# Trunk of feed-forward, forgetting-attention and gated-recurrence layers with RMS normalisation

A Trainium2 kernel in raw Bass, and a series of changes to it. Each change is traced through the code, then its result is given.

The activations `x` stay in SBUF as 8 tiles of 128 by 512, and the kernel takes them through feed-forward stages (`ffn`), an attention stage (`fox`) and a recurrent stage (`lru`). Weights stream as numbered units through two `w_raw` slots; the Activation engine rounds each unit into `w_hi`, the Vector engine puts the remainder into `w_lo`, and the Tensor engine forms each product from three matmuls in `mm3`. For each norm but the last the Activation engine writes `xg_hi` and the Vector engine makes `xg_lo`; for every norm the Activation engine squares the tile into one half of `sq` and the Vector engine adds the half into `ssq`. Each engine has its own instruction queue. Counting semaphores such as `unit_ready`, `unit_done`, `pair_free` and `x_new` order every hand-over between the queues, and several also order steps within one queue.

## The inputs

The reference program's inputs, by name, type and shape:

~~~text
x: float32 [1, 512, 1024]
ffn1_norm: float32 [2, 1024]
ffn1_w_gu: float32 [2, 1024, 5632]
ffn1_w_down: float32 [2, 2816, 1024]
mix_norm: float32 [2, 1024]
ffn2_norm: float32 [2, 1024]
ffn2_w_gu: float32 [2, 1024, 5632]
ffn2_w_down: float32 [2, 2816, 1024]
fox_w_in: float32 [1, 1024, 3088]
fox_b_f: float32 [1, 16]
fox_w_out: float32 [1, 1024, 1024]
lru_w_in: float32 [1, 1024, 2560]
lru_conv_w: float32 [1, 4, 1280]
lru_conv_b: float32 [1, 1280]
lru_w_a: float32 [1, 16, 80, 80]
lru_b_a: float32 [1, 1280]
lru_w_i: float32 [1, 16, 80, 80]
lru_b_i: float32 [1, 1280]
lru_lambda: float32 [1, 1280]
lru_w_out: float32 [1, 1280, 1024]
final_norm: float32 [1024]
~~~

## The kernel

This version passes the check below. Parts that the changes do not touch are left out, as marked.

~~~python
from contextlib import ExitStack
import numpy as np
import concourse.bass as bass
from concourse import mybir
F32 = mybir.dt.float32
F32R = mybir.dt.float32r
ALU = mybir.AluOpType
ACT = mybir.ActivationFunctionType
AX = mybir.AxisListType
ts = bass.ts
P = 128
T = 512
D = 1024
DEPTH = 2
HEADS = 16
HEAD_DIM = D // HEADS
R = (4 * D // 3) // 128 * 128
LRU_BLOCKS = 16
LRU_BLOCK = R // LRU_BLOCKS
TAPS = 4
RG_C = 8.0
D_FF = (8 * D // 3 + 255) // 256 * 256
EPS = 1e-6
KD = D // P
KF = D_FF // P
KR = R // P
TT = T // P
HALF_F = KF // 2
N_FFN = 2 * DEPTH
N_NORMS = 3 * DEPTH + 1
MASKED = -1e30
GATE_HALF = 5
BAND = [[i for i in range(KR)
# ... lines 34 to 36 left out
GATE_BLOCKS = sum(len(BAND[m]) for m in range(GATE_HALF))
COL_GAIN = 0
COL_CONV_W = COL_GAIN + N_NORMS * KD
COL_CONV_B = COL_CONV_W + TAPS * KR
COL_B_A = COL_CONV_B + KR
COL_B_I = COL_B_A + KR
COL_LAMBDA = COL_B_I + KR
COL_B_F = COL_LAMBDA + KR
N_PARAMS = COL_B_F + 1
PAIR = 2 * KD * P
DOWN = HALF_F * P
STREAM = [
# ... lines 49 to 56 left out
BASE, COLS, UNIT_COLS = {}, {}, []
# ... lines 58 to 60 left out
N_UNITS = len(UNIT_COLS)
# ... lines 62 to 66 left out
FREED = {"gu0": 0, "qk": KF, "gu1": KF + KD, "gu2": 2 * KF + KD, "gu3": 3 * KF + KD}
def build_trunk(nc, x_t, params, gu, down, qk, f_w, v_w, fox_out, rec, gates, gate_br, lru_out, out_t):
    ctx = ExitStack()
    with ctx:
        base = (nc.sbuf_base + 31) // 32 * 32
        nc_room = nc.sbuf_bytes_remaining
        ctx.enter_context(nc.sbuf_tensor("slab", [P, (nc.sbuf_bytes_remaining - 64) // 4], F32))
        end = [0]
        def place(at, name, cols, dt=F32, parts=P):
            return nc.alloc_sbuf_tensor_at(name, [parts, cols], dt, offset=base + 4 * at)
        def area(cols):
            at = end[0]
            end[0] = at + (cols + 7) // 8 * 8
            return at
        def sb(name, cols, dt=F32, parts=P):
            return place(area(cols), name, cols, dt, parts)
        def sem(name):
            return ctx.enter_context(nc.semaphore(name))
# ... lines 85 to 124 left out
        PROB_COLS = P * TT * (TT + 1) // 2
# ... lines 126 to 132 left out
        pt_lo = [place(xg_area + (2 * i + 1) * TT * T, f"pt_lo{i}", TT * T, F32R) for i in range(2)]
        f_pack = place(t_area, "f_pack", 4 * T, F32R, HEADS)
        head_tmp = place(sq_at, "head_tmp", 2 * T)
        fl_a = place(h_area + 2 * KD * T + TT * D, "fl_a", T, F32, HEADS)
        fl_b = place(h_area + 2 * KD * T + TT * D + T, "fl_b", T, F32, HEADS)
        fl_c = place(h_area + 2 * KD * T + TT * D + 2 * T, "fl_c", T, F32, HEADS)
        r_gate = place(h_area, "r_gate", KR * T)
        xc = place(h_area + KR * T, "xc", KR * T)
        xc_hi = place(h_area + 2 * KR * T, "xc_hi", KR * T, F32R)
        xc_lo = place(h_area + 3 * KR * T, "xc_lo", KR * T, F32R)
        q_lru = place(h_area + 2 * KR * T, "q_lru", KR * T)
        gt = place(h_area + 3 * KR * T, "gt", KR * T)
        rec_pad = [place(t_area + i * (T + 8), f"rec_pad{i}", T + TAPS - 1) for i in range(2)]
        den = place(t_area + 2 * (T + 8), "den", T)
        gi = [place(sq_at + i * T, f"gi{i}", T) for i in range(2)]
        ps = [ctx.enter_context(nc.psum_tensor(f"ps{b}", [P, T], F32)) for b in range(8)]
        BANK_DOWN, BANK_SSQ, BANK_TOK, BANK_F = 4, 6, 7, 5
        BANK_PT, BANK_O, BANK_GATE, BANK_V = 4, 6, 4, 4
        par_in = sem("par_in")
        x_in = sem("x_in")
        x_tile_in = [sem(f"x_tile_in{k}") for k in range(KD)]
        raw_in = [sem(f"raw_in{i}") for i in range(2)]
        hi_done = sem("hi_done")
        unit_ready = sem("unit_ready")
        unit_done = sem("unit_done")
        pair_free = sem("pair_free")
        x_new = sem("x_new")
        xg_hi_done = sem("xg_hi_done")
        xg_ready = sem("xg_ready")
        sq_done = sem("sq_done")
        ssq_added = sem("ssq_added")
        ssq_mm = sem("ssq_mm")
        sqrt_done = sem("sqrt_done")
        r_ready = sem("r_ready")
        ssq_zero = sem("ssq_zero")
        consts = sem("consts")
        consts_r = sem("consts_r")
        g_ready = sem("g_ready")
        u_ready = sem("u_ready")
        silu_done = sem("silu_done")
        h_made = sem("h_made")
        h_hi_done = sem("h_hi_done")
        h_ready = sem("h_ready")
        tok_mm = sem("tok_mm")
        tok_sqrt = sem("tok_sqrt")
        tok_ready = sem("tok_ready")
        f_step = sem("f_step")
        f_exp = sem("f_exp")
        f_packed = sem("f_packed")
        rows_in = [sem(f"rows_in{i}") for i in range(2)]
        v_raw_done = sem("v_raw_done")
        q_tmp = sem("q_tmp")
        k_tmp = sem("k_tmp")
        head_hi = sem("head_hi")
# ... lines 187 to 202 left out
        rec_ready = sem("rec_ready")
        conv_step = sem("conv_step")
        tap0_done = sem("tap0_done")
        xc_hi_done = sem("xc_hi_done")
# ... lines 207 to 212 left out
        q_step = sem("q_step")
        q_done = sem("q_done")
        root_done = sem("root_done")
        b_done = sem("b_done")
# ... lines 217 to 224 left out
        def gain(n, m):
            return par[:, bass.ds(m + (COL_GAIN + n * KD), 1)]
        def col(base, m):
            return par[:, base + m:base + m + 1]
        def f32(ap):
            return ap.bitcast(F32)
        def rolled(eng, n, body, first=0, last=0, unroll=2):
            for k in range(first):
                body(k, k % unroll)
            turns = (n - first - last) // unroll
            if turns > 0:
                with eng.Fori(0, turns) as i:
                    for s in range(unroll):
                        body(i * unroll + (first + s), (first + s) % unroll)
            for k in range(first + max(turns, 0) * unroll, n):
                body(k, k % unroll)
        def pair_of(h):
            return h // 2
        block = ctx.enter_context(nc.Block())
        @block.sync
        def _(sp_):
            sp_.dma_start(par[:], params).then_inc(par_in, 16)
            for k in range(KD // 2):
                sp_.dma_start(x[:, ts(k, T)], x_t[k]).then_inc(x_tile_in[k], 16)
            def load(dram, base, cols):
                def body(k, s):
                    u = k + base
                    slot = (base + s) % 2
                    if not (isinstance(u, int) and u < 2):
                        sp_.wait_ge(unit_ready, u - 1)
                    sp_.dma_start(w_raw[slot][:, 0:cols],
                                  dram[bass.ds(k, 1)].rearrange("a p n -> (a p) n")).then_inc(raw_in[slot], 16)
                return body
# ... lines 258 to 289 left out
            def rows(h, s):
                if h >= 2:
                    pool.wait_ge(scores_done, (h - 1) * TT)
                slots = head[s][:].rearrange("p (a b n) -> p a b n", a=2, b=2)
                src = f_pack[h:h + 1, :].rearrange("p (a n) -> p a n", a=4)
                pool.dma_start(slots[HEAD_DIM:HEAD_DIM + 1, :, 0, :], src[:, 0:2, :]).then_inc(rows_in[s], 16)
                pool.dma_start(slots[HEAD_DIM + 1:HEAD_DIM + 2, :, 1, :], src[:, 2:4, :]).then_inc(rows_in[s], 16)
# ... lines 297 to 299 left out
        def _(pe):
            def mm3(dst, a_hi, a_lo, b_hi, b_lo, start, stop):
                pe.matmul(dst, a_hi, b_hi, start=start, stop=False)
                pe.matmul(dst, a_hi, b_lo, start=False, stop=False)
                return pe.matmul(dst, a_lo, b_hi, start=False, stop=stop)
            def sum_squares(n):
                pe.wait_ge(ssq_added, KD * (n + 1))
                pe.matmul(ps[BANK_SSQ][:], ones[:], ssq[:], start=True, stop=True).then_inc(ssq_mm, 1)
            def pair_unit(base, pair_base, src_hi, src_lo, bank_free, ready=None, after_first=None):
# ... lines 309 to 325 left out
            def after_two(sem_, before, per_unit):
                def wait(j):
                    if not (isinstance(j, int) and j < 2):
                        pe.wait_ge(sem_, j * per_unit + (before - per_unit))
                return wait
            def xg_wait(n):
                return lambda k: pe.wait_ge(xg_ready, KD * n + k + 1)
            def ffn(f, n):
                gu_k, down_k = f"gu{f}", f"down{f}"
                later = after_two(pair_free, FREED[gu_k], 1)
                def bank_free(j):
                    if f == 1 and isinstance(j, int) and j < 2:
                        pe.wait_ge(x_new, KD * n - KD + KD - 2 + 2 * j)
                    later(j)
                rolled(pe, KF, pair_unit(BASE[gu_k], PAIR_BASE[gu_k], xg_hi, xg_lo, bank_free, xg_wait(n),
                                         lambda: sum_squares(n)), first=2)
                def down_tile(m, s):
# ... lines 343 to 358 left out
            def fox(n):
                def first_stats():
                    sum_squares(n)
                    for tt in range(TT):
                        last = pe.matmul(ps[BANK_TOK][:, tt:tt + 1], ssq[:, ts(tt, P)], ones[:, 0:1],
                                         start=True, stop=True)
                    last.then_inc(tok_mm, 1)
                rolled(pe, KD, pair_unit(BASE["qk"], PAIR_BASE["qk"], xg_hi, xg_lo,
                                         after_two(pair_free, FREED["qk"], 1), xg_wait(n), first_stats), first=2)
                u = BASE["f"]
                pe.wait_ge(unit_ready, u + 1)
# ... lines 370 to 373 left out
                for c in range(2):
                    for half in range(2):
# ... lines 376 to 381 left out
                        if c == 1 and half == 0:
                            pe.wait_ge(pair_free, FREED["qk"] + KD)
                        for kk in range(KD // 2):
                            k = half * (KD // 2) + kk
# ... lines 386 to 391 left out
                def scores(h, s, i):
# ... lines 393 to 399 left out
                    if isinstance(h, int) and h == 0:
                        pe.wait_ge(v_raw_done, 2 * TT)
                    else:
                        pe.wait_ge(exp_done, (h - 1) * TT + (i + 1))
# ... lines 404 to 409 left out
                def transposes(h, s, j):
                    b = s % 2
                    if j == 0:
                        pe.wait_ge(prob_ready, (h + 1) * TT)
                    pe.wait_ge(pt_ready, h * TT + (j + 1))
                    for i in range(j, TT):
                        at_ = P * (i * (i + 1) // 2 + j)
                        last = pe.transpose(ps[BANK_PT + j % 2][:, ts(i, P)], prob[b][:, at_:at_ + P], ident[:])
                    last.then_inc(pt_done, 1)
                def values(h, s, j):
                    b, vb = s % 2, (s // 2) % 2
                    if j == 0:
                        pe.wait_ge(v_ready, pair_of(h) + 1)
                        pe.wait_ge(o_ready, h + 1)
                    pe.wait_ge(pt_ready, h * TT + (j + 3))
                    dst = ps[BANK_O + b][:, j * P:T]
                    kk = slice(j * T + j * P, (j + 1) * T)
                    last = mm3(dst, v_hi[vb][:, ts(j, P)], v_lo[vb][:, ts(j, P)], pt_hi[b][:, kk], pt_lo[b][:, kk],
                               j == 0, j == TT - 1)
                    if j == TT - 1:
                        last.then_inc(pv_done, 1)
                def attend(h, s):
                    more = not (isinstance(h, int) and h == HEADS - 1)
                    for j in range(TT):
                        if more:
                            scores(h + 1, s + 1, j)
                        transposes(h, s, j)
                        if j >= 1:
                            values(h, s, j - 1)
                    values(h, s, TT - 1)
# ... lines 440 to 442 left out
                rolled(pe, KD // 2, pair_unit(BASE["fox_out"], PAIR_BASE["fox_out"], o_hi, o_lo,
                                              after_two(x_new, KD * n, 2),
                                              lambda k: pe.wait_ge(o_ready, 2 * (k + 1) + 2)), first=2)
            def lru(n):
                rolled(pe, KR // 2, pair_unit(BASE["rec"], PAIR_BASE["rec"], xg_hi, xg_lo, after_two(rec_ready, 0, 2),
                                              xg_wait(n), lambda: sum_squares(n)), first=2)
                g = 0
                for i in range(4):
# ... lines 451 to 453 left out
                    for m0 in range(GATE_HALF):
# ... lines 455 to 465 left out
                        g += 1
                rolled(pe, KR // 2, pair_unit(BASE["gate_br"], PAIR_BASE["gate_br"], xg_hi, xg_lo,
                                              after_two(gt_ready, 0, 2)), first=2)
                def out_tile(m, s):
                    u = m + BASE["lru_out"]
# ... lines 471 to 481 left out
                    last.then_inc(unit_done, 1)
                rolled(pe, KD, out_tile, first=2)
            pe.wait_ge(consts, 7)
            ffn(0, 0)
# ... lines 486 to 491 left out
        @block.scalar
        def _(act):
            for k in range(KD // 2, KD):
                act.dma_start(x[:, ts(k, T)], x_t[k]).then_inc(x_tile_in[k], 16)
            def hi_split(u, cols, slot):
                if isinstance(u, int):
                    if u >= N_UNITS:
                        return
                    cols = UNIT_COLS[u]
                act.wait_ge(raw_in[slot], u * 8 + (16 - 8 * slot))
                if not (isinstance(u, int) and u < 2):
                    act.wait_ge(unit_done, u - 1)
                act.activation(w_hi[slot][:, 0:cols], w_raw[slot][:, 0:cols], ACT.Copy).then_inc(hi_done, 1)
            def x_tile(n, m, s):
                c = m + KD * n
                if not (isinstance(c, int) and c < 2):
                    act.wait_ge(ssq_added, c - 1)
                act.wait_ge(x_new, m + (KD * (n - 1) + 1))
                if n < N_NORMS - 1:
                    act.activation(xg_hi[:, ts(m, T)], x[:, ts(m, T)], ACT.Copy, scale=gain(n, m))\
                        .then_inc(xg_hi_done, 1)
                act.activation(sq[:, ts(s, T)], x[:, ts(m, T)], ACT.Square).then_inc(sq_done, 1)
            def root(n):
                act.wait_ge(ssq_mm, n + 1)
                act.activation(r_bc[:], ps[BANK_SSQ][:], ACT.Sqrt, scale=1.0 / D, bias=eps[:]).then_inc(sqrt_done, 1)
            def ffn(f, n):
                gu_k, down_k = f"gu{f}", f"down{f}"
                def gu_unit(j, s):
                    if isinstance(j, int) and j == 0:
                        root(n)
                    hi_split(j + (BASE[gu_k] + 2), PAIR, (BASE[gu_k] + s) % 2)
                    act.wait_ge(g_ready, j + (KF * f + 1))
                    act.activation(g_buf[s][:], g_buf[s][:], ACT.Silu).then_inc(silu_done, 1)
                rolled(act, KF, gu_unit, first=2, last=2)
                def down_tile(m, s):
                    u = m * 2 + (BASE[down_k] + 2)
                    hi_split(u, DOWN, BASE[down_k] % 2)
                    x_tile(n + 1, m, s)
                    hi_split(u + 1, DOWN, (BASE[down_k] + 1) % 2)
                rolled(act, KD, down_tile, last=2)
            def fox(n):
                def qk_unit(j, s):
                    if isinstance(j, int) and j == 0:
                        root(n)
                        act.wait_ge(tok_mm, 1)
                        act.activation(r_tok[:], ps[BANK_TOK][:, 0:TT], ACT.Sqrt, scale=1.0 / D, bias=eps[:])\
                            .then_inc(tok_sqrt, 1)
                    hi_split(j + (BASE["qk"] + 2), PAIR, (BASE["qk"] + s) % 2)
                rolled(act, KD, qk_unit, first=2, last=2)
                hi_split(BASE["f"] + 2, 0, BASE["f"] % 2)
                act.wait_ge(f_step, 2)
# ... lines 543 to 545 left out
                act.wait_ge(f_exp, 2)
                act.activation(fl_b[:], fl_b[:], ACT.Ln, scale=1.0, bias=ones[0:HEADS, 0:1]).then_inc(f_exp, 1)
                for i in range(4):
                    u = BASE["v"] + i
                    hi_split(u + 2, 0, u % 2)
                    if i % 2 == 1:
# ... lines 552 to 554 left out
                        for tt in range(TT):
                            act.activation(v_raw[:, tt * D + c * T:tt * D + (c + 1) * T], ps[BANK_V * (1 - c) + tt][:],
                                           ACT.Copy, scale=r_tok[:, tt:tt + 1]).then_inc(v_raw_done, 1)
                def v_split(pair, vb):
                    if not (isinstance(pair, int) and pair == 0):
                        act.wait_ge(pv_done, pair * 2)
                    act.wait_ge(v_raw_done, 2 * TT)
                    src = v_raw[:].rearrange("p (t n) -> p t n", t=TT)[:, :, ts(pair, P)]
                    act.activation(v_hi[vb][:].rearrange("p (t n) -> p t n", t=TT), src, ACT.Copy)\
                        .then_inc(v_hi_done, 1)
                def expand(h, s):
                    b, ro, pair = s % 2, HEAD_DIM * (s % 2), pair_of(h)
                    if isinstance(h, int) and h == 0:
                        act.wait_ge(tok_sqrt, 1)
                    else:
                        act.wait_ge(head_ready, h)
                    act.wait_ge(pair_free, FREED["qk"] + KD)
                    act.activation(head_tmp[0:HEAD_DIM, 0:T], q_raw[ro:ro + HEAD_DIM, ts(pair, T)], ACT.Copy,
                                   scale=HEAD_DIM ** -0.5).then_inc(q_tmp, 1)
                    act.wait_ge(q_tmp, h + 1)
                    act.wait_ge(k_tmp, h + 1)
                    if not (isinstance(h, int) and h < 2):
                        act.wait_ge(scores_done, (h - 1) * TT)
                    act.activation(head[b][0:HEAD_DIM, 0:2 * T], head_tmp[0:HEAD_DIM, :], ACT.Copy)\
                        .then_inc(head_hi, 1)
                def exp_block(h, s, i):
                    b = s % 2
                    w, at_ = (i + 1) * P, P * (i * (i + 1) // 2)
                    act.wait_ge(max_done, h * TT + (i + 1))
                    if not (isinstance(h, int) and h < 2):
                        act.wait_ge(pt_done, (h - 1) * TT)
                    act.activation(prob[b][:, at_:at_ + w], ps[i][:, 0:w], ACT.Exp,
                                   bias=neg_max[:, b * TT + i:b * TT + i + 1],
                                   accum_out=row_sum[:, b * TT + i:b * TT + i + 1]).then_inc(exp_done, 1)
                def attend(h, s):
                    more = not (isinstance(h, int) and h == HEADS - 1)
                    b = s % 2
                    for j in range(TT):
                        if more:
                            exp_block(h + 1, s + 1, j)
                        act.wait_ge(pt_done, h * TT + (j + 1))
                        if j == 0:
                            act.wait_ge(pv_done, h + 1)
                        act.activation(pt_hi[b][:, j * T + j * P:(j + 1) * T], ps[BANK_PT + j % 2][:, j * P:T],
                                       ACT.Copy).then_inc(pt_hi_done, 1)
                    if not (isinstance(h, int) and h + 2 >= HEADS):
                        if s % 4 != 3:
                            expand(h + 2, s + 2)
                    act.wait_ge(pv_done, h + 3)
                    if s % 4 == 3 and not (isinstance(h, int) and h + 2 >= HEADS):
                        expand(h + 2, s + 2)
                    if s % 2 == 0 and not (isinstance(h, int) and h + 2 >= HEADS):
                        v_split(pair_of(h) + 1, (s // 2 + 1) % 2)
                    ro, pair = HEAD_DIM * b, pair_of(h)
                    act.activation(o_hi[ro:ro + HEAD_DIM, ts(pair, T)], ps[BANK_O + b][ro:ro + HEAD_DIM, :], ACT.Copy)\
                        .then_inc(o_hi_done, 1)
                expand(0, 0)
                expand(1, 1)
                v_split(0, 0)
                for i in range(TT):
                    exp_block(0, 0, i)
                rolled(act, HEADS, attend, last=4, unroll=4)
                def out_unit(j, s):
                    hi_split(j + (BASE["fox_out"] + 2), PAIR, (BASE["fox_out"] + s) % 2)
                    for t in range(2):
                        x_tile(n + 1, j * 2 + t, t)
                rolled(act, KD // 2, out_unit, last=2)
            def lru(n):
                def rec_unit(j, s):
                    if isinstance(j, int) and j == 0:
                        root(n)
                    hi_split(j + (BASE["rec"] + 2), PAIR, (BASE["rec"] + s) % 2)
                    for t in range(2):
                        m = j * 2 + t
                        act.wait_ge(rec_ready, m + 1)
                        act.activation(xc[:, ts(m, T)], rec_pad[t][:, 0:T], ACT.Identity,
                                       scale=par[:, bass.ds(m + COL_CONV_W, 1)],
                                       bias=par[:, bass.ds(m + COL_CONV_B, 1)]).then_inc(tap0_done, 1)
                    for t in range(2):
                        m = j * 2 + t
                        act.wait_ge(conv_step, j * 6 + (5 + t))
                        act.activation(xc_hi[:, ts(m, T)], xc[:, ts(m, T)], ACT.Copy).then_inc(xc_hi_done, 1)
                for j in range(KR // 2):
                    rec_unit(j, j % 2)
                g = 0
                for i in range(4):
                    for m0 in range(GATE_HALF):
                        m = (i // 2) * GATE_HALF + m0
                        if m0 == GATE_HALF - 1:
                            act.wait_ge(unit_done, BASE["gates"] + i + 1)
                        else:
                            act.wait_ge(gate_mm, i * (GATE_HALF - 1) + m0 + 1)
                        if i % 2 == 0:
                            act.activation(r_gate[:, ts(m, T)], ps[BANK_GATE + g % 4][:], ACT.Sigmoid,
                                           bias=col(COL_B_A, m)).then_inc(gate_out, 1)
                        else:
# ... lines 651 to 662 left out
                def gelu(m):
                    act.wait_ge(gt_ready, m + 1)
                    act.activation(gt[:, ts(m, T)], gt[:, ts(m, T)], ACT.Gelu_apprx_tanh).then_inc(gelu_done, 1)
                def y_high(m):
                    act.wait_ge(y_made, m + 1)
                    act.activation(xc_hi[:, ts(m, T)], xc[:, ts(m, T)], ACT.Copy).then_inc(y_hi_done, 1)
                for j in range(KR // 2):
                    hi_split(BASE["gate_br"] + j + 2, 0, (BASE["gate_br"] + j) % 2)
                    if j == 1:
                        for m in range(KR):
                            act.wait_ge(q_done, m + 1)
                            act.activation(q_lru[:, ts(m, T)], q_lru[:, ts(m, T)], ACT.Sqrt).then_inc(root_done, 1)
                    if j >= 2:
# ... lines 676 to 680 left out
                def out_tile(m, s):
                    hi_split(m + (BASE["lru_out"] + 2), COLS["lru_out"], (BASE["lru_out"] + s) % 2)
                    x_tile(n + 1, m, s)
                rolled(act, KD, out_tile, last=2)
            act.wait_ge(par_in, 16)
            act.activation(sp[:, 0:KR], par[:, COL_LAMBDA:COL_LAMBDA + KR], ACT.Abs).then_inc(lam_exp, 1)
            act.wait_ge(lam_exp, 1)
            act.activation(sp[:, KR:2 * KR], sp[:, 0:KR], ACT.Exp, scale=-1.0).then_inc(lam_exp, 1)
            hi_split(0, 0, 0)
            for m in range(KD):
                act.wait_ge(x_tile_in[m], 16)
                act.activation(xg_hi[:, ts(m, T)], x[:, ts(m, T)], ACT.Copy, scale=gain(0, m)).then_inc(xg_hi_done, 1)
                if m >= 2:
                    act.wait_ge(ssq_added, m - 1)
                act.activation(sq[:, ts(m % 2, T)], x[:, ts(m, T)], ACT.Square).then_inc(sq_done, 1)
                if m == 1:
# ... lines 697 to 706 left out
        def _(dve):
            def lo_split(u, cols, slot):
                if isinstance(u, int):
                    if u >= N_UNITS:
                        return
                    cols = UNIT_COLS[u]
                dve.wait_ge(hi_done, u + 1)
                dve.tensor_tensor(w_lo[slot][:, 0:cols], w_raw[slot][:, 0:cols], f32(w_hi[slot][:, 0:cols]),
                                  ALU.subtract).then_inc(unit_ready, 1)
            def norm_low(n, m):
                c = m + KD * n
                if n < N_NORMS - 1:
                    dve.wait_ge(xg_hi_done, c + 1)
                    dve.scalar_tensor_tensor(out=xg_lo[:, ts(m, T)], in0=x[:, ts(m, T)], scalar=gain(n, m),
                                             in1=f32(xg_hi[:, ts(m, T)]), op0=ALU.mult, op1=ALU.subtract)\
                        .then_inc(xg_ready, 1)
            def add_square(n, m, s):
                c = m + KD * n
                dve.wait_ge(sq_done, c + 1)
                dve.wait_ge(ssq_added, c) if not (isinstance(c, int) and c == 0) else None
                dve.tensor_tensor(ssq[:], ssq[:], sq[:, ts(s, T)], ALU.add).then_inc(ssq_added, 1)
            def update_x(n, m, bank, factor):
                dve.scalar_tensor_tensor(out=x[:, ts(m, T)], in0=ps[bank][:], scalar=factor, in1=x[:, ts(m, T)],
                                         op0=ALU.mult, op1=ALU.add).then_inc(x_new, 1)
            def make_r(n):
                dve.wait_ge(sqrt_done, n + 1)
                dve.reciprocal(r_bc[:], r_bc[:]).then_inc(r_ready, 1)
                if n == 1:
                    dve.wait_ge(tok_mm, 1)
                dve.memset(ssq[:], 0.0).then_inc(ssq_zero, 1)
                dve.wait_ge(r_ready, n + 1)
                dve.wait_ge(ssq_zero, n + 2)
            def ffn(f, n):
                gu_k, down_k = f"gu{f}", f"down{f}"
                def gu_unit(j, s):
                    c = j + KF * f
                    bank = 2 * ((PAIR_BASE[gu_k] + s) % 2)
                    if isinstance(j, int) and j == 0:
                        make_r(n)
                    dve.wait_ge(unit_done, j + (BASE[gu_k] + 1))
                    dve.tensor_tensor(g_buf[s][:], ps[bank][:], r_bc[:], ALU.mult).then_inc(g_ready, 1)
                    dve.tensor_tensor(u_buf[s][:], ps[bank + 1][:], r_bc[:], ALU.mult).then_inc(pair_free, 1)
                    lo_split(j + (BASE[gu_k] + 2), PAIR, (BASE[gu_k] + s) % 2)
                    dve.wait_ge(silu_done, c + 1)
                    dve.wait_ge(pair_free, j + (FREED[gu_k] + 1))
                    dve.tensor_tensor(u_buf[s][:], g_buf[s][:], u_buf[s][:], ALU.mult).then_inc(h_made, 1)
                    dve.wait_ge(h_made, c + 1)
                    dve.tensor_copy(h_hi[:, ts(j, T)], u_buf[s][:]).then_inc(h_hi_done, 1)
                    dve.wait_ge(h_hi_done, c + 1)
                    dve.tensor_tensor(h_lo[:, ts(j, T)], u_buf[s][:], f32(h_hi[:, ts(j, T)]), ALU.subtract)\
                        .then_inc(h_ready, 1)
                rolled(dve, KF, gu_unit, first=2, last=2)
                def down_tile(m, s):
                    u = m * 2 + (BASE[down_k] + 2)
                    lo_split(u, DOWN, BASE[down_k] % 2)
                    dve.wait_ge(unit_done, u)
                    update_x(n + 1, m, BANK_DOWN + s, 0.5)
                    norm_low(n + 1, m)
                    add_square(n + 1, m, s)
                    lo_split(u + 1, DOWN, (BASE[down_k] + 1) % 2)
                rolled(dve, KD, down_tile, last=2)
            def fox(n):
                def qk_unit(j, s):
                    bank = 2 * ((PAIR_BASE["qk"] + s) % 2)
                    if isinstance(j, int) and j == 0:
                        make_r(n)
                        dve.wait_ge(tok_sqrt, 1)
                        dve.reciprocal(r_tok[:], r_tok[:]).then_inc(tok_ready, 1)
                    dve.wait_ge(unit_done, j + (BASE["qk"] + 1))
                    dve.tensor_tensor(q_raw[:, ts(j, T)], ps[bank][:], r_bc[:], ALU.mult)
                    dve.tensor_tensor(k_raw[:, ts(j, T)], ps[bank + 1][:], r_bc[:], ALU.mult).then_inc(pair_free, 1)
                    lo_split(j + (BASE["qk"] + 2), PAIR, (BASE["qk"] + s) % 2)
                rolled(dve, KD, qk_unit, first=2, last=2)
                dve.wait_ge(unit_done, BASE["f"] + 1)
                hp = slice(0, HEADS)
                dve.tensor_tensor(fl_a[:], ps[BANK_F][hp, :], r_bc[hp, :], ALU.mult).then_inc(f_step, 1)
                dve.wait_ge(f_step, 1)
                dve.tensor_scalar(fl_a[:], fl_a[:], par[hp, COL_B_F:COL_B_F + 1], None, ALU.add).then_inc(f_step, 1)
                lo_split(BASE["f"] + 2, 0, BASE["f"] % 2)
                dve.memset(f32(one_zero[:, 0:T]), 1.0).then_inc(f_step, 1)
                dve.memset(f32(one_zero[:, T:2 * T]), 0.0).then_inc(f_step, 1)
                dve.memset(fl_c[:], 1.0).then_inc(f_step, 1)
                dve.wait_ge(f_exp, 3)
                dve.scalar_tensor_tensor(out=fl_a[:], in0=fl_a[:], scalar=0.0, in1=fl_b[:], op0=ALU.min,
                                         op1=ALU.subtract).then_inc(f_step, 1)
                dve.wait_ge(f_step, 6)
                dve.tensor_tensor_scan(fl_b[:], fl_c[:], fl_a[:], 0.0, ALU.mult, ALU.add).then_inc(f_step, 1)
                dve.wait_ge(f_step, 7)
# ... lines 795 to 800 left out
                for i in range(4):
                    lo_split(BASE["v"] + i + 2, 0, (BASE["v"] + i) % 2)
                def expand(h, s):
                    b, ro, pair = s % 2, HEAD_DIM * (s % 2), pair_of(h)
                    dve.wait_ge(*((pair_free, FREED["qk"] + KD) if isinstance(h, int) and h == 0 else (head_ready, h)))
                    dve.tensor_copy(head_tmp[0:HEAD_DIM, T:2 * T], k_raw[ro:ro + HEAD_DIM, ts(pair, T)])\
                        .then_inc(k_tmp, 1)
                    dve.wait_ge(head_hi, h + 1)
                    dve.tensor_tensor(head[b][0:HEAD_DIM, 2 * T:4 * T], head_tmp[0:HEAD_DIM, :],
                                      f32(head[b][0:HEAD_DIM, 0:2 * T]), ALU.subtract).then_inc(head_ready, 1)
                def v_split(pair, vb):
                    dve.wait_ge(v_hi_done, pair + 1)
                    src = v_raw[:].rearrange("p (t n) -> p t n", t=TT)[:, :, ts(pair, P)]
                    dve.tensor_tensor(v_lo[vb][:].rearrange("p (t n) -> p t n", t=TT), src,
                                      f32(v_hi[vb][:]).rearrange("p (t n) -> p t n", t=TT), ALU.subtract)\
                        .then_inc(v_ready, 1)
                def max_block(h, s, i):
                    b = s % 2
                    dve.wait_ge(scores_done, h * TT + (i + 1))
                    dve.tensor_reduce(neg_max[:, b * TT + i:b * TT + i + 1], ps[i][:, 0:(i + 1) * P], AX.X, ALU.max,
                                      negate=True).then_inc(max_done, 1)
                def normalise(h, s):
                    b = s % 2
                    dve.wait_ge(exp_done, (h + 1) * TT)
                    dve.reciprocal(row_rcp[:, ts(b, TT)], row_sum[:, ts(b, TT)]).then_inc(rcp_done, 1)
                    dve.wait_ge(rcp_done, h + 1)
                    for i in range(TT):
                        w, at_ = (i + 1) * P, P * (i * (i + 1) // 2)
                        dve.tensor_scalar(prob[b][:, at_:at_ + w], prob[b][:, at_:at_ + w],
                                          row_rcp[:, b * TT + i:b * TT + i + 1], None, ALU.mult).then_inc(prob_ready, 1)
                def attend(h, s):
# ... lines 832 to 848 left out
                    dve.tensor_tensor(o_lo[ro:ro + HEAD_DIM, ts(pair, T)], ps[BANK_O + b][ro:ro + HEAD_DIM, :],
                                      f32(o_hi[ro:ro + HEAD_DIM, ts(pair, T)]), ALU.subtract).then_inc(o_ready, 1)
                expand(0, 0)
                expand(1, 1)
# ... lines 853 to 872 left out
            def lru(n):
                dve.memset(rec_pad[0][:, 0:TAPS - 1], 0.0)
                dve.memset(rec_pad[1][:, 0:TAPS - 1], 0.0)
                def rec_unit(j, s):
                    bank = 2 * ((PAIR_BASE["rec"] + s) % 2)
                    if isinstance(j, int) and j == 0:
                        make_r(n)
                    dve.wait_ge(unit_done, j + (BASE["rec"] + 1))
                    for t in range(2):
                        dve.tensor_tensor(rec_pad[t][:, TAPS - 1:TAPS - 1 + T], ps[bank + t][:], r_bc[:], ALU.mult)\
                            .then_inc(rec_ready, 1)
                    lo_split(j + (BASE["rec"] + 2), PAIR, (BASE["rec"] + s) % 2)
                    for tap in range(1, TAPS):
                        for t in range(2):
                            m = j * 2 + t
                            if tap == 1:
                                dve.wait_ge(tap0_done, m + 1)
                            else:
                                dve.wait_ge(conv_step, conv_count(j, tap - 1, t))
                            xm = xc[:, ts(m, T)]
                            dve.scalar_tensor_tensor(out=xm, in0=rec_pad[t][:, tap:tap + T],
                                                     scalar=par[:, bass.ds(m + (COL_CONV_W + tap * KR), 1)],
                                                     in1=xm, op0=ALU.mult, op1=ALU.add).then_inc(conv_step, 1)
                    for t in range(2):
                        m = j * 2 + t
                        dve.wait_ge(xc_hi_done, m + 1)
                        dve.tensor_tensor(xc_lo[:, ts(m, T)], xc[:, ts(m, T)], f32(xc_hi[:, ts(m, T)]), ALU.subtract)\
                            .then_inc(xc_ready, 1)
                def conv_count(j, tap, t):
                    return j * 6 + (2 * (tap - 1) + t + 1)
                for j in range(KR // 2):
                    rec_unit(j, j % 2)
                g = 0
                for i in range(4):
                    for m0 in range(GATE_HALF):
                        m = (i // 2) * GATE_HALF + m0
                        g += 1
                        if i % 2 == 1:
                            dve.wait_ge(gate_out, g)
                            dve.tensor_tensor(xc[:, ts(m, T)], gi[m % 2][:], xc[:, ts(m, T)], ALU.mult).then_inc(gi_used, 1)
                    lo_split(BASE["gates"] + i + 2, 0, (BASE["gates"] + i) % 2)
                def one_minus_a2(m):
                    qm = q_lru[:, ts(m, T)]
                    dve.wait_ge(tanh_done, m + 1)
                    if m:
                        dve.wait_ge(q_done, m)
                    dve.tensor_scalar(den[:], qm, 1.0, None, ALU.add).then_inc(q_step, 1)
                    dve.wait_ge(q_step, 2 * m + 1)
                    dve.reciprocal(den[:], den[:]).then_inc(q_step, 1)
                    dve.wait_ge(q_step, 2 * m + 2)
                    dve.scalar_tensor_tensor(out=qm, in0=qm, scalar=2.0, in1=den[:], op0=ALU.mult, op1=ALU.mult)\
                        .then_inc(q_done, 1)
                def recur(m):
                    xm, qm = xc[:, ts(m, T)], q_lru[:, ts(m, T)]
                    dve.wait_ge(root_done, m + 1)
                    dve.tensor_tensor(xm, qm, xm, ALU.mult).then_inc(b_done, 1)
                    dve.wait_ge(b_done, m + 1)
                    dve.wait_ge(a_done, m + 1)
                    dve.tensor_tensor_scan(qm, r_gate[:, ts(m, T)], xm, 0.0, ALU.mult, ALU.add).then_inc(scan_done, 1)
                def gated(m):
                    dve.wait_ge(scan_done, m + 1)
                    dve.wait_ge(gelu_done, m + 1)
                    dve.tensor_tensor(xc[:, ts(m, T)], q_lru[:, ts(m, T)], gt[:, ts(m, T)], ALU.mult).then_inc(y_made, 1)
                def y_low(m):
                    dve.wait_ge(y_hi_done, m + 1)
                    dve.tensor_tensor(xc_lo[:, ts(m, T)], xc[:, ts(m, T)], f32(xc_hi[:, ts(m, T)]), ALU.subtract)\
                        .then_inc(y_ready, 1)
                for m in range(0, 4):
                    one_minus_a2(m)
                for j in range(KR // 2):
                    bank = 2 * ((PAIR_BASE["gate_br"] + j) % 2)
                    dve.wait_ge(unit_done, BASE["gate_br"] + j + 1)
                    for t in range(2):
# ... lines 946 to 962 left out
                def out_tile(m, s):
                    dve.wait_ge(unit_done, m + (BASE["lru_out"] + 1))
                    update_x(n + 1, m, BANK_DOWN + s, 1.0)
                    norm_low(n + 1, m)
                    add_square(n + 1, m, s)
                    lo_split(m + (BASE["lru_out"] + 2), COLS["lru_out"], (BASE["lru_out"] + s) % 2)
                rolled(dve, KD, out_tile, last=2)
            dve.memset(ssq[:], 0.0).then_inc(ssq_zero, 1)
            dve.wait_ge(par_in, 16)
            lam = par[:, COL_LAMBDA:COL_LAMBDA + KR]
            dve.wait_ge(ssq_zero, 1)
# ... lines 974 to 981 left out
            def step(ins):
                n_step[0] += 1
                ins.then_inc(lam_step, 1)
                dve.wait_ge(lam_step, n_step[0])
# ... lines 986 to 1009 left out
    def pairs(w, groups, n):
        if groups == 2:
            return w.reshape(KD, P, 2, n, P).transpose(3, 1, 0, 2, 4).reshape(n, P, PAIR)
        return w.reshape(KD, P, n, 2, P).transpose(2, 1, 0, 3, 4).reshape(n, P, PAIR)
    def interleave(w1, w2):
        return [w[i] for i in range(DEPTH) for w in (w1, w2)]
# ... lines 1016 to 1055 left out
def kernel(**inputs):
# ... lines 1057 to 1060 left out
    for name, a in lay_out({k: np.asarray(v) for k, v in inputs.items()}).items():
        a = np.ascontiguousarray(a)
        arrays[f"in_{name}_dram"] = a
        args.append(nc.dram_tensor(f"in_{name}_dram", a.shape, mybir.dt.from_np(a.dtype), kind="ExternalInput").ap())
    args.append(nc.dram_tensor("out_dram", (KD, P, T), F32, kind="ExternalOutput").ap())
# ... lines 1066 to 1069 left out
~~~

## The check

Each version is built for the chip and then run in the instruction-level simulator with its race detector on. The run must end, and the outputs must be finite and agree with the reference within bounds. A version can fail by a data race (a PSUM bank conflict among them), a semaphore race, a deadlock, NaN or inf, wrong values, a read of memory that it has not written, or a refusal by the build. The simulator fills memory that was never written with NaN and refuses most reads of bytes that still belong to an earlier tile.

## Change 1, to the kernel above

~~~diff
--- before.py
+++ after.py
@@ -149,7 +149,6 @@
         BANK_DOWN, BANK_SSQ, BANK_TOK, BANK_F = 4, 6, 7, 5
         BANK_PT, BANK_O, BANK_GATE, BANK_V = 4, 6, 4, 4
         par_in = sem("par_in")
-        x_in = sem("x_in")
         x_tile_in = [sem(f"x_tile_in{k}") for k in range(KD)]
         raw_in = [sem(f"raw_in{i}") for i in range(2)]
         hi_done = sem("hi_done")
@@ -166,9 +165,7 @@
         r_ready = sem("r_ready")
         ssq_zero = sem("ssq_zero")
         consts = sem("consts")
-        consts_r = sem("consts_r")
         g_ready = sem("g_ready")
-        u_ready = sem("u_ready")
         silu_done = sem("silu_done")
         h_made = sem("h_made")
         h_hi_done = sem("h_hi_done")
@@ -598,14 +595,13 @@
                         act.activation(pt_hi[b][:, j * T + j * P:(j + 1) * T], ps[BANK_PT + j % 2][:, j * P:T],
                                        ACT.Copy).then_inc(pt_hi_done, 1)
                     if not (isinstance(h, int) and h + 2 >= HEADS):
-                        if s % 4 != 3:
-                            expand(h + 2, s + 2)
+                        expand(h + 2, s + 2)
+                        if s % 2 == 0:
+                            pair = pair_of(h)
+                            v_split(pair + 1, (s // 2 + 1) % 2)
                     act.wait_ge(pv_done, h + 3)
-                    if s % 4 == 3 and not (isinstance(h, int) and h + 2 >= HEADS):
-                        expand(h + 2, s + 2)
-                    if s % 2 == 0 and not (isinstance(h, int) and h + 2 >= HEADS):
-                        v_split(pair_of(h) + 1, (s // 2 + 1) % 2)
                     ro, pair = HEAD_DIM * b, pair_of(h)
+                    act.wait_ge(v_raw_done, 2 * TT)
                     act.activation(o_hi[ro:ro + HEAD_DIM, ts(pair, T)], ps[BANK_O + b][ro:ro + HEAD_DIM, :], ACT.Copy)\
                         .then_inc(o_hi_done, 1)
                 expand(0, 0)
~~~

The change drops three semaphore declarations and, in the Activation engine's `attend`, runs `expand` and `v_split`, for each head that has them, before the wait for `pv_done` at `h + 3`, adding a `v_raw_done` wait before the `o_hi` copy. Two things are to be checked: whether `v_split` overwrites `v_hi[vb]` only after the last `values` matmul reading it, and whether every wait inside the moved `expand` can be met before `o_hi_done` rises.

Each head adds one to `pv_done` at its last `values` matmul, and the `o_hi` copy of head h waits for `h + 3`, so that matmul is count h + 3. On even h, `v_split(pair + 1, (s // 2 + 1) % 2)` waits for twice its pair index, 2(h/2 + 1) = h + 2, which is head h - 1. The slot it fills last held the pair of heads h - 2 and h - 1. MATMULs complete in program order (the Trainium skill, "TensorE: Matmul & The Clock Gate"), and `values` awaited `v_ready`, which the Vector engine raises after its own read of the slot, so no read of the slot is open.

`expand(h + 2, s + 2)` waits for `head_ready` h + 2, `k_tmp` h + 3 and `scores_done` 4(h + 1). The scores are in, since `exp_block(h + 1, s + 1, j)` ran just above. The Vector engine's `expand` raises `k_tmp` before it waits for `head_hi`, and has no `o_hi_done` wait. The removed lines also put `expand` above the `o_hi` copy; only `pv_done` has left its front, so nothing new holds it. `head_ready` and `scores_done` still cover the last reads of `head_tmp` and `head[b]`. `v_split(0, 0)` has already waited for `v_raw_done` at 8.

Verdict: it passes the check.

Result: the version passed the check.

## Change 2, on top of change 1

~~~diff
--- before.py
+++ after.py
@@ -149,6 +149,7 @@
         BANK_DOWN, BANK_SSQ, BANK_TOK, BANK_F = 4, 6, 7, 5
         BANK_PT, BANK_O, BANK_GATE, BANK_V = 4, 6, 4, 4
         par_in = sem("par_in")
+        x_in = sem("x_in")
         x_tile_in = [sem(f"x_tile_in{k}") for k in range(KD)]
         raw_in = [sem(f"raw_in{i}") for i in range(2)]
         hi_done = sem("hi_done")
@@ -165,7 +166,9 @@
         r_ready = sem("r_ready")
         ssq_zero = sem("ssq_zero")
         consts = sem("consts")
+        consts_r = sem("consts_r")
         g_ready = sem("g_ready")
+        u_ready = sem("u_ready")
         silu_done = sem("silu_done")
         h_made = sem("h_made")
         h_hi_done = sem("h_hi_done")
@@ -501,12 +504,14 @@
                 act.activation(w_hi[slot][:, 0:cols], w_raw[slot][:, 0:cols], ACT.Copy).then_inc(hi_done, 1)
             def x_tile(n, m, s):
                 c = m + KD * n
-                if not (isinstance(c, int) and c < 2):
-                    act.wait_ge(ssq_added, c - 1)
                 act.wait_ge(x_new, m + (KD * (n - 1) + 1))
+                act.wait_ge(par_in, 16)
                 if n < N_NORMS - 1:
                     act.activation(xg_hi[:, ts(m, T)], x[:, ts(m, T)], ACT.Copy, scale=gain(n, m))\
                         .then_inc(xg_hi_done, 1)
+                if not (isinstance(c, int) and c < 2):
+                    act.wait_ge(ssq_added, c - 1)
+                act.wait_ge(par_in, 16)
                 act.activation(sq[:, ts(s, T)], x[:, ts(m, T)], ACT.Square).then_inc(sq_done, 1)
             def root(n):
                 act.wait_ge(ssq_mm, n + 1)
@@ -628,7 +633,7 @@
                                        bias=par[:, bass.ds(m + COL_CONV_B, 1)]).then_inc(tap0_done, 1)
                     for t in range(2):
                         m = j * 2 + t
-                        act.wait_ge(conv_step, j * 6 + (5 + t))
+                        act.wait_ge(conv_step, m * 3 + 3)
                         act.activation(xc_hi[:, ts(m, T)], xc[:, ts(m, T)], ACT.Copy).then_inc(xc_hi_done, 1)
                 for j in range(KR // 2):
                     rec_unit(j, j % 2)
@@ -727,8 +732,6 @@
             def make_r(n):
                 dve.wait_ge(sqrt_done, n + 1)
                 dve.reciprocal(r_bc[:], r_bc[:]).then_inc(r_ready, 1)
-                if n == 1:
-                    dve.wait_ge(tok_mm, 1)
                 dve.memset(ssq[:], 0.0).then_inc(ssq_zero, 1)
                 dve.wait_ge(r_ready, n + 1)
                 dve.wait_ge(ssq_zero, n + 2)
@@ -744,7 +747,7 @@
                     dve.tensor_tensor(u_buf[s][:], ps[bank + 1][:], r_bc[:], ALU.mult).then_inc(pair_free, 1)
                     lo_split(j + (BASE[gu_k] + 2), PAIR, (BASE[gu_k] + s) % 2)
                     dve.wait_ge(silu_done, c + 1)
-                    dve.wait_ge(pair_free, j + (FREED[gu_k] + 1))
+                    dve.wait_ge(pair_free, j + (PAIR_BASE[gu_k] + 1))
                     dve.tensor_tensor(u_buf[s][:], g_buf[s][:], u_buf[s][:], ALU.mult).then_inc(h_made, 1)
                     dve.wait_ge(h_made, c + 1)
                     dve.tensor_copy(h_hi[:, ts(j, T)], u_buf[s][:]).then_inc(h_hi_done, 1)
@@ -772,7 +775,7 @@
                     dve.tensor_tensor(q_raw[:, ts(j, T)], ps[bank][:], r_bc[:], ALU.mult)
                     dve.tensor_tensor(k_raw[:, ts(j, T)], ps[bank + 1][:], r_bc[:], ALU.mult).then_inc(pair_free, 1)
                     lo_split(j + (BASE["qk"] + 2), PAIR, (BASE["qk"] + s) % 2)
-                rolled(dve, KD, qk_unit, first=2, last=2)
+                    rolled(dve, KD, qk_unit, first=2, last=2)
                 dve.wait_ge(unit_done, BASE["f"] + 1)
                 hp = slice(0, HEADS)
                 dve.tensor_tensor(fl_a[:], ps[BANK_F][hp, :], r_bc[hp, :], ALU.mult).then_inc(f_step, 1)
@@ -910,8 +913,6 @@
                 def one_minus_a2(m):
                     qm = q_lru[:, ts(m, T)]
                     dve.wait_ge(tanh_done, m + 1)
-                    if m:
-                        dve.wait_ge(q_done, m)
                     dve.tensor_scalar(den[:], qm, 1.0, None, ALU.add).then_inc(q_step, 1)
                     dve.wait_ge(q_step, 2 * m + 1)
                     dve.reciprocal(den[:], den[:]).then_inc(q_step, 1)
~~~

The change redeclares three semaphores, reorders `x_tile` waits, alters `conv_step` and `pair_free` thresholds, drops `tok_mm` and `q_done` waits, and indents the Vector engine's `rolled` call for `qk_unit`. Two things are to be checked: whether `qk_unit` still runs once for each `j` of `fox`, and whether `conv_step` at `m * 3 + 3` means that tile `m` of `xc` has its last tap.

On the Vector engine, `rolled(dve, KD, qk_unit, first=2, last=2)` now stands inside `qk_unit`, and no other printed line calls that function. It runs 0 times instead of 8. `make_r(1)`, eight `pair_free` increments and the `lo_split` of units 40 to 47 are lost. `ffn(0, 0)` has 22 + 16 = 38 units and splits two ahead, so `unit_ready` stands at 40.

The Vector engine goes straight to `dve.wait_ge(unit_done, BASE["f"] + 1)`: 38 + 8 + 1 = 47. The Tensor engine can run qk pairs 0 and 1. Pair 2 needs `w_lo` of unit 40, and unit 46 stands behind `pe.wait_ge(unit_ready, u + 1)`, again 47. In the printed code only `lo_split` raises `unit_ready`, and the next one is queued behind the Vector engine's wait. Neither side can move.

`conv_step` reaches 6j + 5 + t at a tile's last tap, while `m * 3 + 3` is 6j + 3 for t = 0, one tap short. That is a second fault, as are the `PAIR_BASE` threshold and the lost `tok_mm` wait. The first two lie in stages after `fox`, the third in the skipped `make_r(1)`.

Verdict: it deadlocks.

Result: the version deadlocked.

~~~text
DeadlockException: Deadlock detected!
simulate(): machine quiescent with 17 timeline(s) still parked — deadlock:
  core 0 I-1317: parked on SemWait { wait: SyncWait { sync_type: semaphore, id: 113, ant_name: Some("unit_ready"), wait_mode: sem_ge_reg, wait_value: None, wait_reg: Some("PE_tmp_1313") }, receive_overhead_ns: 12 }
  core 0 I-5184: parked on SemWait { wait: SyncWait { sync_type: semaphore, id: 110, ant_name: Some("raw_in0"), wait_mode: sem_ge_reg, wait_value: None, wait_reg: Some("Activation_tmp_5180") }, receive_overhead_ns: 4 }
  core 0 I-593: parked on SemWait { wait: SyncWait { sync_type: semaphore, id: 138, ant_name: Some("f_packed"), wait_mode: sem_ge_imm, wait_value: Some(1), wait_reg: None }, receive_overhead_ns: 8 }
[cut]
~~~

## Change 3, on top of change 1

~~~diff
--- before.py
+++ after.py
@@ -149,6 +149,7 @@
         BANK_DOWN, BANK_SSQ, BANK_TOK, BANK_F = 4, 6, 7, 5
         BANK_PT, BANK_O, BANK_GATE, BANK_V = 4, 6, 4, 4
         par_in = sem("par_in")
+        x_in = sem("x_in")
         x_tile_in = [sem(f"x_tile_in{k}") for k in range(KD)]
         raw_in = [sem(f"raw_in{i}") for i in range(2)]
         hi_done = sem("hi_done")
@@ -165,7 +166,9 @@
         r_ready = sem("r_ready")
         ssq_zero = sem("ssq_zero")
         consts = sem("consts")
+        consts_r = sem("consts_r")
         g_ready = sem("g_ready")
+        u_ready = sem("u_ready")
         silu_done = sem("silu_done")
         h_made = sem("h_made")
         h_hi_done = sem("h_hi_done")
@@ -501,12 +504,14 @@
                 act.activation(w_hi[slot][:, 0:cols], w_raw[slot][:, 0:cols], ACT.Copy).then_inc(hi_done, 1)
             def x_tile(n, m, s):
                 c = m + KD * n
-                if not (isinstance(c, int) and c < 2):
-                    act.wait_ge(ssq_added, c - 1)
                 act.wait_ge(x_new, m + (KD * (n - 1) + 1))
+                act.wait_ge(par_in, 16)
                 if n < N_NORMS - 1:
                     act.activation(xg_hi[:, ts(m, T)], x[:, ts(m, T)], ACT.Copy, scale=gain(n, m))\
                         .then_inc(xg_hi_done, 1)
+                if not (isinstance(c, int) and c < 2):
+                    act.wait_ge(ssq_added, c - 1)
+                act.wait_ge(par_in, 16)
                 act.activation(sq[:, ts(s, T)], x[:, ts(m, T)], ACT.Square).then_inc(sq_done, 1)
             def root(n):
                 act.wait_ge(ssq_mm, n + 1)
@@ -744,7 +749,7 @@
                     dve.tensor_tensor(u_buf[s][:], ps[bank + 1][:], r_bc[:], ALU.mult).then_inc(pair_free, 1)
                     lo_split(j + (BASE[gu_k] + 2), PAIR, (BASE[gu_k] + s) % 2)
                     dve.wait_ge(silu_done, c + 1)
-                    dve.wait_ge(pair_free, j + (FREED[gu_k] + 1))
+                    dve.wait_ge(pair_free, j + (PAIR_BASE[gu_k] + 1))
                     dve.tensor_tensor(u_buf[s][:], g_buf[s][:], u_buf[s][:], ALU.mult).then_inc(h_made, 1)
                     dve.wait_ge(h_made, c + 1)
                     dve.tensor_copy(h_hi[:, ts(j, T)], u_buf[s][:]).then_inc(h_hi_done, 1)
@@ -910,8 +915,6 @@
                 def one_minus_a2(m):
                     qm = q_lru[:, ts(m, T)]
                     dve.wait_ge(tanh_done, m + 1)
-                    if m:
-                        dve.wait_ge(q_done, m)
                     dve.tensor_scalar(den[:], qm, 1.0, None, ALU.add).then_inc(q_step, 1)
                     dve.wait_ge(q_step, 2 * m + 1)
                     dve.reciprocal(den[:], den[:]).then_inc(q_step, 1)
~~~

The change redeclares three semaphores, reorders the waits in `x_tile`, bases `gu_unit`'s `pair_free` threshold on `PAIR_BASE` instead of `FREED`, and removes the `q_done` wait from `one_minus_a2`. Two things are to be checked: whether `j + (PAIR_BASE[gu_k] + 1)` equals the `pair_free` increments made by then for every `gu_k`, and whether `den` is rewritten only after the previous tile's last read of it.

`pair_free` rises once per trip of the Vector engine's `gu_unit` and `qk_unit`: 22 in `ffn(0, 0)`, 8 in `fox`. `FREED["gu1"]` is that sum, `KF + KD` = 30. `PAIR_BASE` numbers the pair units themselves and has an entry for `"fox_out"` too, whose `KD // 2` = 4 pairs give their banks back through `x_new`. The lines that fill `PAIR_BASE` are left out; counted this way it is 0 for `gu0`, as `FREED` is, and 22 + 8 + 4 = 34 for `gu1`.

In trip 0 of `ffn` with f = 1, the write of `u_buf[s]` raises `pair_free` to 31. The same trip then waits for 0 + 34 + 1 = 35. The four missing increments belong to trips 1 to 4, queued on the Vector engine behind this wait, and no printed line of another engine raises the semaphore. The Activation engine stops for trip 1's `g_ready`, 24 against 23, which also lies behind it. The circle is closed.

As for `den`, its last read is the operation that raises `q_done`; with the wait removed, only the Vector queue's order precedes the next `tensor_scalar`. That code is in `lru`. The f == 1 branch of `bank_free` waits for the `x_new` of the stage just before, which is how the `fox_out` pairs give their banks back, so this `ffn` follows `fox` directly and `lru` is never reached.

Verdict: it deadlocks.

Result: the version deadlocked.

~~~text
DeadlockException: Deadlock detected!
simulate(): machine quiescent with 12 timeline(s) still parked — deadlock:
  Core 0: DVE waits for an instruction of its own.
  The program has branches, so an instruction said to be still to come may never run.
  Core 0: DVE is stuck at I-7416 (TensorTensor, kernel.py:753): pair_free (Sem115) is 31 and must be >= 35. DVE I-7423 (TensorTensor, kernel.py:749) would add 1, but comes 4 instructions after this wait, on the same engine; 16 more instructions would add to it.
  Core 0: ACT is stuck at I-5713 (Activation, kernel.py:526): g_ready (Sem127) is 23 and must be >= 24. DVE I-7422 (TensorTensor, kernel.py:748) would add 1, but comes 3 instructions after I-7416, where DVE is stuck; 16 more instructions would add to it.
  Core 0: SP is stuck at I-8517 (FusedRegOps, just before kernel.p
~~~
